# Two-layer forward pass: gated convolution, then rotary attention with paged cache

A Trainium2 kernel in Tile, and a series of changes to it. Each change is traced through the code, then its result is given.

The kernel streams 80 weight slabs through SBUF: DMA fills a "raw" tile, ScalarE writes its rounded part in hi, VectorE writes the remainder in lo, and TensorE sums three matmuls per slab and chunk into an "acc" PSUM tile (slabs 2 and 3 into a "big" one). Slabs 0 to 39 are the gated convolution layer and its output projection, and slabs 40 to 79 are attention and its output projection; each layer ends in a residual normalization held in xf. Work around the matmuls is registered with at(n, phase, f) and issued by begin(n) in a fixed order of phases ("peh" and "s2" by run between the matmuls), and the block runs under tc.manual_schedule(), so each engine takes its instructions in the order of the code. Tiles with one tag share bufs slots, so a first write waits for the last reader of the slot's earlier tile. Data dependences between engines and DMAs are carried by semaphores that the build derives from the tile accesses.

## The inputs

The reference program's inputs, by name, type and shape:

~~~text
x_prompt: float32 [1, 256, 1024]
x_sample: float32 [8, 1, 1024]
state_conv: float32 [1, 8, 2, 1024]
cache_k: float32 [1, 20, 128, 8, 128]
cache_v: float32 [1, 20, 128, 8, 128]
page_table: int32 [8, 2]
w_in_conv: float32 [1, 1024, 4096]
w_conv: float32 [1, 3, 1024]
w_out_conv: float32 [1, 1024, 1024]
w_in_attn: float32 [1, 1024, 4096]
w_out_attn: float32 [1, 1024, 1024]
ln_g: float32 [2, 1024]
ln_b: float32 [2, 1024]
~~~

## The kernel

This version passes the check below.

~~~python
import math
from contextlib import ExitStack
import numpy as np
import concourse.bass as bass
import concourse.bacc as bacc
import concourse.tile as tile
from concourse import bass_utils, mybir
F32 = mybir.dt.float32
F32R = mybir.dt.float32r
BF16 = mybir.dt.bfloat16
I32 = mybir.dt.int32
AF = mybir.ActivationFunctionType
ALU = mybir.AluOpType
AX = mybir.AxisListType
D = 1024
T = 256
B = 8
N = T + B
NB = 8
NPAGE = 20
ALPHA = math.sqrt(2.0)
EPS = 1e-5
WARM = 8
NU = 7
SCALE = 128.0 ** -0.5
C_W = 0
C_ST = 56
C_ID = C_ST + 128
C_COS = C_ID + 128
C_SIN = C_COS + N
C_END = C_SIN + N
SWAP = [(j + 16) % 32 for j in range(32)]
def build(tc, a):
    nc = tc.nc
    pe, act, dve, pool, sp = nc.tensor, nc.scalar, nc.vector, nc.gpsimd, nc.sync
    with ExitStack() as top:
        top.enter_context(tc.manual_schedule())
        cp = top.enter_context(tc.tile_pool(name="cp", bufs=1))
        wp = top.enter_context(tc.tile_pool(name="wp", bufs=1))
        kvp = top.enter_context(tc.tile_pool(name="kvp", bufs=8))
        lnp = top.enter_context(tc.tile_pool(name="lnp", bufs=1))
        psp = top.enter_context(tc.tile_pool(name="psp", bufs=1, space=bass.MemoryType.PSUM))
        def acc_tile():
            return psp.tile([128, 512], F32, tag="acc", bufs=3, name="acc")[:, 0:N + 2]
        def att_tile(nm):
            return psp.tile([128, 512], F32, tag="att", bufs=3, name=nm)
        def big_tile(nm):
            return psp.tile([128, 1024], F32, tag="big", name=nm)
        warm = cp.tile([128, 512], BF16, name="warm")
        pool.memset(warm, 0.0)
        wt = big_tile("warmp")
        for i in range(WARM):
            pe.matmul(wt[:, 0:512], warm[:, 0:128], warm, start=True, stop=True)
        xf = cp.tile([128, NB, N], F32, name="xf")
        pair = [[cp.tile([128, NB, N + 2], F32R, name=f"m{i}{c}") for c in "hl"] for i in range(2)]
        cst = cp.tile([128, C_END], F32, name="cst")
        idb = cp.tile([128, 256], BF16, name="idb")
        pt = cp.tile([1, 16], I32, name="pt")
        ident = cst[:, C_ID:C_ID + 128]
        def col(j, f):
            return cst[:, C_W + 8 * j + f:C_W + 8 * j + f + 1]
        raws, his, los = {}, {}, {}
        def load(n):
            raws[n] = wp.tile([128, 8, 128], F32, tag="raw", bufs=4, name=f"raw{n}")
            if n >= 4:
                sp.dma_start(raws[n], a["w"][n - 4])
        def hi(n, sl=np.s_[:, :, :]):
            if n not in his:
                his[n] = wp.tile([128, 8, 128], F32R, tag="hi", bufs=6, name=f"hi{n}")
            act.copy(his[n][sl], raws[n][sl])
        def lo(n, sl=np.s_[:, :, :]):
            if n not in los:
                los[n] = wp.tile([128, 8, 128], F32R, tag="lo", bufs=6, name=f"lo{n}")
            dve.tensor_sub(los[n][sl], raws[n][sl], his[n].bitcast(F32)[sl])
        def mm(acc, n, mv, ks, first=True, last=True):
            mh, ml = mv
            w = acc.shape[-1]
            for k in ks:
                wh, wl = his[n][:, k, :], los[n][:, k, :]
                pe.matmul(acc, wh, mh[:, k, 0:w], start=first and k == ks[0], stop=False)
                pe.matmul(acc, wh, ml[:, k, 0:w], start=False, stop=False)
                pe.matmul(acc, wl, mh[:, k, 0:w], start=False, stop=last and k == ks[-1])
        hooks = {}
        def at(n, phase, f, *args):
            hooks.setdefault((n, phase), []).append(lambda: f(*args))
        def run(n, phase):
            for f in hooks.pop((n, phase), []):
                f()
        hi_slot = {4: 3, 5: 3, 6: 4, 7: 4, 8: 5, 9: 5, 10: 6, 38: 34, 46: 43, 47: 45, 48: 46,
                   49: 46, 50: 47, 51: 48, 52: 48, 53: 49, 54: 49, 78: 74}
        lo_slot = {4: 3, 5: 3, 46: 45, 51: 49, 52: 49, 53: 50, 54: 50}
        for n in range(4, 80):
            hs = hi_slot.get(n, n - 5)
            ls = lo_slot.setdefault(n, hs + 1)
            late = "3" if 46 <= n < 50 else ""
            at(hs, "hi" + late, hi, n)
            at(ls, "lo" + late, lo, n)
            if n >= 8:
                at(max(lo_slot.get(n - 4, 0) + 1, 3) if n >= 8 else 3, "dma", load, n)
        def begin(n):
            for ph in ("dma", "pe", "s0", "hi", "lo", "s1", "hi3", "lo3"):
                run(n, ph)
        def x_split(k0, k1):
            act.copy(pair[0][0][:, k0:k1, 0:N], xf[:, k0:k1])
            dve.tensor_sub(pair[0][1][:, k0:k1, 0:N], xf[:, k0:k1],
                           pair[0][0].bitcast(F32)[:, k0:k1, 0:N])
        for i in range(4):
            load(i)
        act.dma_start(xf[:, 0], a["x"][:, 0])
        sp.dma_start(raws[0][:, 0:2], a["w0"][0, :, 0:2])
        sp.dma_start(raws[0][:, 2:4], a["w0"][0, :, 2:4])
        sp.dma_start(xf[:, 1], a["x"][:, 1])
        sp.dma_start(raws[0][:, 4:8], a["w0"][0, :, 4:8])
        for i in range(1, 4):
            sp.dma_start(xf[:, 2 * i:2 * i + 2], a["x"][:, 2 * i:2 * i + 2])
            sp.dma_start(raws[i][:, 0:4], a["w0"][i, :, 0:4])
            sp.dma_start(raws[i][:, 4:8], a["w0"][i, :, 4:8])
        sp.dma_start(cst[:, 0:C_ID], a["cst"][:, 0:C_ID])
        for n in range(4, 8):
            load(n)
        epst = cp.tile([128, 1], F32, name="epst")
        pool.memset(epst, EPS)
        dummy = cp.tile([128, 1], F32, name="dummy")
        def table(func):
            act.activation(dummy, epst, func)
        table(AF.Silu)
        hi(0, np.s_[:, 0:2, :])
        x_split(0, 1)
        lo(0, np.s_[:, 0:2, :])
        hi(0, np.s_[:, 2:4, :])
        lo(0, np.s_[:, 2:4, :])
        x_split(1, 2)
        hi(0, np.s_[:, 4:8, :])
        lo(0, np.s_[:, 4:8, :])
        for i in range(1, 4):
            x_split(2 * i, 2 * i + 2)
            for h in range(2):
                hi(i, np.s_[:, 4 * h:4 * h + 4, :])
                lo(i, np.s_[:, 4 * h:4 * h + 4, :])
        ones2 = cp.tile([128, 128], F32, name="ones2")
        pool.memset(ones2, 1.0 / 256)
        onem = cp.tile([128, 2, 32], F32, name="onem")
        pool.memset(onem[:, 0], -1.0 / 1024)
        pool.memset(onem[:, 1], 1.0 / 1024)
        sel = cp.tile([128, 4, 128], F32, name="sel")
        pool.memset(sel, 0.0)
        for j in range(4):
            pool.memset(sel[32 * j:32 * j + 1, j], 1.0)
        kv_tiles = {}
        KV = [("k", pg, b2) for pg in range(2) for b2 in range(2)] + \
             [("v", pg, b2) for pg in range(2) for b2 in range(2)]
        def kv_load(step, j):
            kind, pg, b2 = KV[step]
            i = 2 * (2 * j + b2) + pg
            t = kvp.tile([128, 8, 128], F32, tag="kv", name=f"kv{step}_{j}")
            kv_tiles[step, j] = t
            r = sp.value_load(pt[0:1, i:i + 1], min_val=0, max_val=NPAGE - 1)
            sp.dma_start(t, a["kc" if kind == "k" else "vc"][bass.ds(r, 1)].rearrange(
                "o p h t -> (o p) h t"))
        G = N // 4
        class Norm:
            def __init__(self, gi):
                self.gi = gi
            def t(self, nm, n=N):
                return lnp.tile([128, n], F32, tag=nm, name=f"{nm}{self.gi}")
            def evac(self, m, acc):
                x = xf[:, m]
                if m < 3:
                    dve.scalar_tensor_tensor(x, x, ALPHA, acc, ALU.mult, ALU.add)
                else:
                    dve.tensor_add(x, x, acc)
                if m == 1:
                    self.sr = self.t("sr")
                    pool.tensor_tensor(self.sr, xf[:, 0], xf[:, 1], ALU.add)
            def sums(self, m):
                self.square(m)
                if m < 7:
                    pool.tensor_tensor(self.sr, self.sr, xf[:, m], ALU.add)
            def square(self, m):
                if m == 0:
                    self.q = self.t("q")
                    act.activation(self.q, xf[:, 0], AF.Square)
                    return
                s = lnp.tile([128, N], F32, tag="sqm", bufs=2, name=f"sqm{m}{self.gi}")
                act.activation(s, xf[:, m], AF.Square)
                if m < 7:
                    pool.tensor_tensor(self.q, self.q, s, ALU.add)
                self.last_sq = s
            def shift_mm(self):
                self.p0 = att_tile("ln0")[:, 0:N]
                pe.matmul(self.p0, ones2, self.sr, start=True, stop=True)
            def shift_copy(self):
                self.s0 = self.t("s0")
                act.copy(self.s0, self.p0)
            def shift_ahead(self, m):
                dve.scalar_tensor_tensor(xf[:, m], xf[:, m], ALPHA, self.s0,
                                         ALU.mult, ALU.subtract)
            def shift_back(self):
                for m in range(3):
                    pool.tensor_tensor(xf[:, m], xf[:, m], self.s0, ALU.subtract)
                pool.tensor_tensor(self.sr, xf[:, 0], xf[:, 1], ALU.add)
                pool.tensor_tensor(self.sr, self.sr, xf[:, 2], ALU.add)
            def stats_mm(self):
                self.mean = att_tile("ln0")
                self.e2 = att_tile("ln1")
                def acc(p, w, src, first, last):
                    for j in range(4):
                        pe.matmul(p[32 * j:32 * j + 32, 0:G], w, src[:, G * j:G * j + G],
                                  start=first, stop=last)
                acc(self.mean, onem[:, 0], self.sr, True, False)
                acc(self.e2, onem[:, 1], self.q, True, False)
                acc(self.mean, onem[:, 0], xf[:, 7], False, True)
                acc(self.e2, onem[:, 1], self.last_sq, False, True)
            def stats(self):
                self.st = self.t("st", 2 * G)
                var = self.t("var", G)
                act.copy(self.st[:, 0:G], self.mean[:, 0:G])
                act.activation(var, self.mean[:, 0:G], AF.Square)
                dve.tensor_sub(var, self.e2[:, 0:G], var)
                act.activation(var, var, AF.Sqrt, bias=epst)
                dve.reciprocal(self.st[:, G:2 * G], var)
            def bcast_mm(self, c0, c1):
                ps = [att_tile(f"lnb{i}") for i in range(2)]
                w = G * (c1 - c0)
                for j in range(4):
                    pe.matmul(ps[j // 2][:, w * (j % 2):w * (j % 2) + w], sel[:, j],
                              self.st[:, G * c0:G * c1], start=True, stop=True)
                return ps
            def bcast(self, nm, ps, c, n):
                t = self.t(nm)
                for i in range(2):
                    act.copy(t[:, 2 * G * i:2 * G * i + 2 * G].rearrange("p (j r) -> p j r", j=2),
                             ps[i][:, 0:2 * n * G].rearrange("p (j r) -> p j r", j=2)[:, :, G * c:G * c + G])
                return t
            def gcol(self, m):
                return col(3 + 2 * self.gi, m)
            def bcol(self, m):
                return col(4 + 2 * self.gi, m)
        def out_proj(ln, n0, g):
            at(n0 + 3, "pe", ln.shift_mm)
            at(n0 + 3, "s0", ln.shift_copy)
            for m in range(3, 8):
                at(n0 + 3 + (m > 4), "s1", ln.shift_ahead, m)
            at(n0 + 3, "s1", ln.shift_back)
            for m in range(3):
                at(n0 + 4, "s1", ln.square, m)
            for m in range(3, 7):
                at(n0 + m + 1, "s1", ln.sums, m)
        def out_slabs(ln, n0, g):
            ln.acc = {}
            for m in range(2):
                begin(n0 + m)
                ln.acc[m] = acc_tile()[:, 0:N]
                mm(ln.acc[m], n0 + m, g, range(7), last=False)
            for m in range(2):
                mm(ln.acc[m], n0 + m, g, range(7, 8), first=False)
                at(n0 + 2, "s0", ln.evac, m, ln.acc[m])
            for m in range(2, 8):
                begin(n0 + m)
                ln.acc[m] = acc_tile()[:, 0:N]
                mm(ln.acc[m], n0 + m, g, range(8))
                if m < 7:
                    at(n0 + m + 1, "s0", ln.evac, m, ln.acc[m])
        ln = Norm(0)
        with tc.tile_pool(name="l0", bufs=2) as p0:
            st = cst[:, C_ST:C_ST + 128].rearrange("p (r f b) -> p r f b", r=2, f=8)
            cs = p0.tile([128, 8, 8], F32, bufs=1, name="cs")
            cs2 = p0.tile([128, 8, 8], F32, bufs=1, name="cs2")
            uo = p0.tile([128, 8, 10], F32, bufs=1, name="uo")
            g = pair[1]
            def bc(j):
                return cst[:, 8 * j:8 * j + 8].rearrange("p (f o) -> p f o", o=1).to_broadcast([128, 8, 8])
            def cs_prep():
                pool.tensor_tensor(cs, st[:, 0], bc(0), ALU.mult)
                pool.tensor_tensor(cs2, st[:, 1], bc(1), ALU.mult)
                pool.tensor_tensor(cs, cs, cs2, ALU.add)
            def tmp(nm, n=N):
                return p0.tile([128, n], F32, tag=nm, name=nm)
            h_t, up_t, conv_t, z_t, m_t = {}, {}, {}, {}, {}
            def u_mul(f, acc):
                up = up_t[f] = tmp("up", N + 2)
                pool.memset(up[:, 0:2], 0.0)
                dve.tensor_mul(up[:, 2:N + 2], acc, h_t[f])
                pool.tensor_copy(uo[:, f], up[:, T:N + 2])
            def conv(f):
                up = up_t[f]
                t1 = tmp("t1")
                pool.tensor_copy(t1[:, T:N], cs[:, f])
                t0 = tmp("t0", T)
                act.activation(t0, up[:, 0:T], AF.Copy, scale=col(0, f))
                dve.scalar_tensor_tensor(t1[:, 0:T], up[:, 1:T + 1], col(1, f), t0,
                                         ALU.mult, ALU.add)
                cv = conv_t[f] = tmp("cv")
                dve.scalar_tensor_tensor(cv, up[:, 2:N + 2], col(2, f), t1, ALU.mult, ALU.add)
            def gate(f, acc):
                m1 = m_t[f] = tmp("m1")
                dve.tensor_mul(m1, acc, conv_t[f])
                dve.tensor_mul(m1, m1, z_t[f])
            def g_split(f):
                act.copy(g[0][:, f, 0:N], m_t[f])
                dve.tensor_sub(g[1][:, f, 0:N], m_t[f], g[0].bitcast(F32)[:, f, 0:N])
            def evac0(part, f, acc, n):
                if part == 2:
                    h_t[f] = tmp("h")
                    at(n, "s0", act.copy, h_t[f], acc)
                elif part == 1:
                    at(n, "s0", u_mul, f, acc)
                    at(n, "s0" if n == 4 else "s1", conv, f)
                elif part == 3:
                    z_t[f] = tmp("zs")
                    at(n, "s0", act.activation, z_t[f], acc, AF.Silu)
                else:
                    at(n, "s0", gate, f, acc)
                    at(n, "s1", g_split, f)
            two = big_tile("acc2")
            accs = [acc_tile()[:, 0:N], acc_tile()[:, 0:N], two[:, 0:N], two[:, 512:512 + N]]
            cs_prep()
            for k in range(8):
                for s in range(4):
                    o = (k % 2) * 4 + s
                    wh, wl = his[k // 2][:, o, :], los[k // 2][:, o, :]
                    mh, ml = pair[0][0][:, k, 0:N], pair[0][1][:, k, 0:N]
                    pe.matmul(accs[s], wh, mh, start=k == 0, stop=False)
                    pe.matmul(accs[s], wh, ml, start=False, stop=False)
                    pe.matmul(accs[s], wl, mh, start=False, stop=k == 7)
            begin(3)
            ORDER = (2, 1, 3, 0)
            for s in range(4):
                evac0(ORDER[s], 0, accs[s], 4)
            def late_loads():
                sp.dma_start(cst[:, C_ID:C_END], a["cst"][:, C_ID:C_END])
                sp.dma_start(pt, a["pt"])
                sp.dma_start(idb, a["idb"])
            at(10, "dma", late_loads)
            for i in range(8):
                at(12 + i, "dma", kv_load, i // 4, i % 4)
            for n in range(4, 32):
                begin(n)
                acc = acc_tile()[:, 0:N]
                mm(acc, n, pair[0], range(8))
                evac0(ORDER[n % 4], n // 4, acc, n + 1)
            def cs_store():
                sp.dma_start(a["cs_o"], uo)
                sp.dma_start(a["st_o"], cst[:, C_ST + 64:C_ST + 128])
            at(34, "dma", cs_store)
            def cg_h(m):
                act.activation(pair[0][0][:, m, 0:N], xf[:, m], AF.Copy, scale=ln.gcol(m))
            def cg_l(m):
                dve.scalar_tensor_tensor(pair[0][1][:, m, 0:N], xf[:, m], ln.gcol(m),
                                         pair[0][0].bitcast(F32)[:, m, 0:N],
                                         ALU.mult, ALU.subtract)
            def gb_cols():
                gb = cst[:, C_W + 24:C_W + 40].rearrange("p (c f) -> p f c", c=2)
                act.copy(pair[0][0][:, :, N:N + 2], gb)
                dve.tensor_sub(pair[0][1][:, :, N:N + 2], gb, pair[0][0].bitcast(F32)[:, :, N:N + 2])
            at(33, "s1", gb_cols)
            at(33, "s1", table, AF.Sqrt)
            for m in range(3, 7):
                at(33 + m, "s1", cg_h, m)
                at(33 + m, "s1", cg_l, m)
            out_proj(ln, 32, g)
            for m in range(3):
                at(37 + m, "s1", cg_h, m)
                at(37 + m, "s1", cg_l, m)
            out_slabs(ln, 32, g)
            ln.evac(7, ln.acc[7])
            ln.sums(7)
            cg_h(7)
            cg_l(7)
        with tc.tile_pool(name="l1", bufs=1) as p1:
            x1 = pair[1]
            g = pair[0]
            cos = cst[:, C_COS:C_COS + N]
            sin = cst[:, C_SIN:C_SIN + N]
            qh = [p1.tile([128, N], F32, name=f"q{h}") for h in range(8)]
            kh = [p1.tile([128, N], F32, name=f"k{h}") for h in range(8)]
            qs = p1.tile([128, 8, 8], F32, name="qs")
            ks = p1.tile([128, 8, 8], F32, name="ks")
            vs = p1.tile([128, 8, 8], F32, name="vs")
            zs = p1.tile([128, 8, 8], F32, name="zs")
            os_ = p1.tile([128, 8, 8], F32, name="os_")
            zq = p1.tile([128, 264 + 2048], F32, name="zq")
            od = zq[:, 0:1024]
            pr = p1.tile([128, 4, 32], F32, name="pr")
            pd = p1.tile([128, 257], F32, name="pd")
            pm = [[p1.tile([128, 4, 32], F32, name=f"pm{b}{pg}") for pg in range(2)] for b in range(2)]
            own = p1.tile([128, 128], F32, name="own")
            dg = p1.tile([128, 128], F32, name="dg")
            dst = p1.tile([128, 4], F32, name="dst")
            onesf = p1.tile([128, 128], F32, name="onesf")
            def zero_fill():
                pool.memset(zq, 0.0)
                pool.memset(pr, 0.0)
                pool.memset(onesf, 1.0)
                for b in range(2):
                    for pg in range(2):
                        pool.memset(pm[b][pg], 0.0)
            rp = {}
            def q_evac(h, acc):
                act.copy(qh[h], acc[:, 0:N])
                pool.tensor_copy(qs[:, h], qh[h][:, T:N])
            def u_evac(h, acc):
                uv = u_t[h] = p1.tile([128, 2], F32, tag="uv", bufs=3, name="uv")
                dve.tensor_copy(uv, acc[:, N:N + 2])
                t2 = t2_t[h] = p1.tile([128, N], F32, tag="t2", bufs=2, name="t2")
                dve.scalar_tensor_tensor(t2, ln.nd, uv[:, 0:1], acc[:, 0:N], ALU.mult, ALU.add)
                dve.tensor_mul(t2, t2, ln.rs)
            def u_fin(h):
                act.activation(qh[h], t2_t[h], AF.Identity, bias=u_t[h][:, 1:2])
                pool.tensor_copy(qs[:, h], qh[h][:, T:N])
            u_t, t2_t = {}, {}
            def rp_tile(w, q4):
                if (w, q4) not in rp:
                    rp[w, q4] = p1.tile([128, N], F32, tag="rp", bufs=3, name="rp")
                return rp[w, q4]
            def k_evac(h, acc):
                i = h % 4
                act.copy(kh[h], acc)
                act.copy(rp_tile(1, h // 4)[32 * i:32 * i + 32, :], acc[0:32, :])
            def q_rows(h):
                i = h % 4
                act.copy(rp_tile(0, h // 4)[32 * i:32 * i + 32, :], qh[h][0:32, :])
            def rope(w, q4):
                r = rp[w, q4]
                s = p1.tile([128, N], F32, tag="rsh", name="rsh")
                dve.stream_shuffle(s, r, SWAP)
                dve.tensor_mul(r, r, cos)
                dve.tensor_mul(s, s, sin)
                dve.tensor_add(r, r, s)
            def rows_back(w, h):
                i = h % 4
                t = (qh, kh)[w][h]
                act.copy(t[0:32, :], rp[w, h // 4][32 * i:32 * i + 32, :])
                if w:
                    pool.tensor_copy(ks[:, h], t[:, T:N])
            def qs_rope():
                q_ = qs.rearrange("p h b -> p (h b)")[0:32, :]
                t = p1.tile([32, 64], F32, name="qsr")
                dve.stream_shuffle(t, q_, SWAP)
                dve.tensor_scalar(q_, q_, cos[0:32, T:T + 1], None, ALU.mult)
                dve.scalar_tensor_tensor(q_, t, sin[0:32, T:T + 1], q_, ALU.mult, ALU.add)
            def k_store(h):
                sp.dma_start(a["k_o"][h], kh[h])
            vh, vt = {}, {}
            def v_evac(h, acc):
                vh[h] = p1.tile([128, N], F32, tag="vh", bufs=2, name="vh")
                act.copy(vh[h], acc)
                pool.tensor_copy(vs[:, h], vh[h][:, T:N])
            def v_store(h):
                sp.dma_start(a["v_o"][h], vh[h])
            v_ps = {}
            def v_tr(h):
                t = v_ps[h] = att_tile("vtp")
                for i in range(2):
                    pe.transpose(t[:, 128 * i:128 * i + 128], vh[h][:, 128 * i:128 * i + 128], ident)
            def v_cp(h):
                vt[h] = p1.tile([128, 256], F32, tag="vt", bufs=2, name="vt")
                act.copy(vt[h], v_ps[h][:, 0:256])
            P_t, PT_t, s_ps, pt_ps, o_ps = {}, {}, {}, {}, {}
            def s_mm(h):
                s = s_ps[h] = att_tile("s")
                i_, mk = idb[:, 0:128], idb[:, 128:256]
                pe.matmul(s[:, 0:128], qh[h][:, 0:128], kh[h][:, 0:128], start=True, stop=False)
                pe.matmul(s[:, 0:128], i_, mk, start=False, stop=True)
                pe.matmul(s[:, 128:384], qh[h][:, 128:256], kh[h][:, 0:256], start=True, stop=False)
                pe.matmul(s[:, 256:384], i_, mk, start=False, stop=True)
            def s_soft(h):
                s = s_ps[h]
                P = P_t[h] = p1.tile([128, 384], F32, tag="P", bufs=2, name="P")
                mx = p1.tile([128, 8], F32, tag="mx", bufs=2, name="mx")
                for i, sl in enumerate((np.s_[:, 0:128], np.s_[:, 128:384])):
                    dve.tensor_reduce(mx[:, i:i + 1], s[sl], AX.X, ALU.max, negate=True)
                dve.tensor_scalar(mx[:, 2:4], mx[:, 0:2], SCALE, None, ALU.mult)
                for i, sl in enumerate((np.s_[:, 0:128], np.s_[:, 128:384])):
                    act.activation(P[sl], s[sl], AF.Exp, bias=mx[:, 2 + i:3 + i], scale=SCALE,
                                   accum_out=mx[:, 4 + i:5 + i])
                dve.reciprocal(mx[:, 6:8], mx[:, 4:6])
                for i, sl in enumerate((np.s_[:, 0:128], np.s_[:, 128:384])):
                    dve.tensor_scalar(P[sl], P[sl], mx[:, 6 + i:7 + i], None, ALU.mult)
            def p_tr(h):
                t = pt_ps[h] = att_tile("pt")
                P = P_t[h]
                for i in range(3):
                    pe.transpose(t[:, 128 * i:128 * i + 128], P[:, 128 * i:128 * i + 128], ident)
            def p_cp(h):
                PT_t[h] = p1.tile([128, 384], F32, tag="PT", bufs=2, name="PT")
                act.copy(PT_t[h], pt_ps[h][:, 0:384])
            def pv(h):
                t = o_ps[h] = att_tile("o")
                PT = PT_t[h]
                pe.matmul(t[:, 0:256], vt[h][:, 0:128], PT[:, 0:256], start=True, stop=False)
                pe.matmul(t[:, 128:256], vt[h][:, 128:256], PT[:, 256:384], start=False, stop=True)
            def o_cp(h):
                act.copy(qh[h][:, 0:T], o_ps[h][:, 0:T])
            sd = [None]
            def slots(ap, b2):
                return ap[:, :, 8 * b2:8 * b2 + 8]
            def jhc(ap, b2):
                return ap.rearrange("p h (j c) -> p j h c", c=2)[:, :, :, b2]
            def zq_fill():
                for b2 in range(2):
                    dv = zq[:, 264 * b2:264 * b2 + 2048].rearrange("p (j r) -> p j r", r=512)[:, :, 0:264] \
                        .rearrange("p j (h r) -> p j h r", r=33)[:, :, :, 0]
                    dve.tensor_copy(dv, jhc(qs, b2))
            def qk(step):
                _, pg, b2 = KV[step]
                if step == 0:
                    sd[0] = big_tile("sd")
                s = sd[0]
                for h in range(8):
                    for j in range(4):
                        o = j * 512 + b2 * 256 + h * 32
                        pe.matmul(s[32 * j:32 * j + 32, 128 * pg:128 * pg + 128], zq[:, o:o + 32],
                                  kv_tiles[step, j][:, h, :],
                                  start=b2 == 0 and h == 0, stop=b2 == 1 and h == 7)
            def own_score():
                for b2 in range(2):
                    dve.tensor_mul(slots(pr, b2), jhc(qs, b2), jhc(ks, b2))
            def own_mm():
                pe.matmul(sd[0][:, 256:257], pr.rearrange("p j r -> p (j r)"), onesf[:, 0:1],
                          start=True, stop=True)
            def soft_d():
                s = sd[0][:, 0:257]
                dve.tensor_reduce(dst[:, 0:1], s, AX.X, ALU.max, negate=True)
                dve.tensor_scalar(dst[:, 1:2], dst[:, 0:1], SCALE, None, ALU.mult)
                act.activation(pd, s, AF.Exp, bias=dst[:, 1:2], scale=SCALE, accum_out=dst[:, 2:3])
                dve.reciprocal(dst[:, 3:4], dst[:, 2:3])
                dve.tensor_scalar(pd, pd, dst[:, 3:4], None, ALU.mult)
                dve.tensor_scalar(dg, ident, pd[:, 256:257], None, ALU.mult)
            pdt = [None]
            def pd_tr():
                t = pdt[0] = att_tile("pdt")
                for pg in range(2):
                    pe.transpose(t[:, 128 * pg:128 * pg + 128], pd[:, 128 * pg:128 * pg + 128], ident)
                pe.matmul(t[:, 256:384], onesf, dg, start=True, stop=True)
            def pd_cp():
                t = pdt[0]
                for b2 in range(2):
                    for pg in range(2):
                        sv = t[:, 128 * pg:128 * pg + 128].rearrange("p (j r) -> p j r", r=32)
                        act.copy(slots(pm[b2][pg], b2), slots(sv, b2))
                act.copy(own, t[:, 256:384])
            dps = [None]
            def pvd(step):
                _, pg, b2 = KV[step]
                if step == 4:
                    dps[0] = big_tile("dps")
                for c in range(2):
                    for j in range(4):
                        pe.matmul(dps[0][32 * j:32 * j + 32, 512 * c:512 * c + 512],
                                  pm[b2][pg][:, j, :],
                                  kv_tiles[step, j].rearrange("p h t -> p (h t)")[:, 512 * c:512 * c + 512],
                                  start=step == 4, stop=step == 7)
            def od_copy():
                dve.tensor_copy(od[:, 0:512], dps[0][:, 0:512])
                act.copy(od[:, 512:1024], dps[0][:, 512:1024])
            def od_tr():
                t = dps[0] = big_tile("odt")
                for h in range(8):
                    pe.transpose(t[:, 128 * h:128 * h + 128], od[:, 128 * h:128 * h + 128], ident)
            def os_fin():
                t = dps[0]
                tt = p1.tile([128, 8, 8], F32, name="tt")
                ow = own.rearrange("p (j r) -> p j r", r=32)
                for b2 in range(2):
                    dve.tensor_mul(jhc(tt, b2), slots(ow, b2), jhc(vs, b2))
                for h in range(8):
                    src = t[:, 128 * h:128 * h + 128].rearrange("p (j c r) -> p j c r", c=4, r=8)[:, :, 0:2, h]
                    dve.tensor_add(os_[:, h].rearrange("p (j c) -> p j c", c=2), src,
                                   tt[:, h].rearrange("p (j c) -> p j c", c=2))
            late = {"n": 0}
            g_t = {}
            def z_evac(f, acc):
                z = p1.tile([128, N], F32, tag="z", bufs=2, name="z")
                act.activation(z, acc, AF.Silu)
                if late["n"]:
                    n_ = N
                    pool.tensor_copy(qh[f][:, T:N], os_[:, f])
                else:
                    n_ = T
                    pool.tensor_copy(zs[:, f], z[:, T:N])
                gt = p1.tile([128, N], F32, tag="gt", bufs=2, name="gt")
                g_t[f] = gt[:, 0:n_]
                dve.tensor_mul(gt[:, 0:n_], z[:, 0:n_], qh[f][:, 0:n_])
            def g_split(f):
                n_ = g_t[f].shape[-1]
                act.copy(g[0][:, f, 0:n_], g_t[f])
                dve.tensor_sub(g[1][:, f, 0:n_], g_t[f], g[0].bitcast(F32)[:, f, 0:n_])
            def g_batch(nf):
                gt = p1.tile([128, 8, 8], F32, name="gtb")
                dve.tensor_mul(gt[:, 0:nf], os_[:, 0:nf], zs[:, 0:nf])
                act.copy(g[0][:, 0:nf, T:N], gt[:, 0:nf])
                dve.tensor_sub(g[1][:, 0:nf, T:N], gt[:, 0:nf], g[0].bitcast(F32)[:, 0:nf, T:N])
                late["n"] = nf
            def x1_mul(m):
                dve.tensor_mul(xf[:, m], xf[:, m], ln.rs)
            def x1_affine(m):
                c = xf[:, m]
                act.activation(c, c, AF.Identity, bias=ln.bcol(m), scale=ln.gcol(m))
                act.copy(x1[0][:, m, 0:N], c)
            def x1_low(m):
                dve.tensor_sub(x1[1][:, m, 0:N], xf[:, m], x1[0].bitcast(F32)[:, m, 0:N])
            S = 40
            for h in range(8):
                at(S + 8 + h // 2, "s1", q_rows, h)
            for w, q4, n in ((0, 0, 10), (0, 1, 12), (1, 0, 12), (1, 1, 16)):
                at(S + n, "s1", rope, w, q4)
                for i in range(4):
                    at(S + n + 1, "s1", rows_back, w, 4 * q4 + i)
            for h in range(8):
                at(S + (15 if h < 4 else 19) + h % 4, "dma", k_store, h)
                at(S + 18 + h, "dma", v_store, h)
            at(S + 1, "s1", zero_fill)
            at(S + 8, "s1", qs_rope)
            at(S + 8, "s1", zq_fill)
            for i, n in enumerate((10, 11, 13, 15)):
                at(S + n, "pe", qk, i)
            at(S + 14, "s1", table, AF.Exp)
            at(S + 18, "s1", own_score)
            at(S + 19, "pe", own_mm)
            at(S + 19, "s1", soft_d)
            at(S + 20, "pe", pd_tr)
            at(S + 20, "s1", pd_cp)
            for st_, n in ((2, 11), (3, 12), (4, 14), (5, 16), (6, 22), (7, 23)):
                for j in range(4):
                    at(S + n + j // 2, "dma", kv_load, st_, j)
            for i, n in enumerate((21, 22, 24, 26)):
                at(S + n, "pe", pvd, 4 + i)
            at(S + 26, "s1", od_copy)
            at(S + 27, "pe", od_tr)
            at(S + 27, "s1", os_fin)
            at(S + 28, "s1", g_batch, 4)
            for h in range(8):
                n = S + 16 + h
                at(n, "pe", s_mm, h)
                at(n, "s1", s_soft, h)
                at(n + 1, "peh", p_tr, h)
                at(n + 1, "peh", v_tr, h)
                at(n + 1, "s2", p_cp, h)
                at(n + 1, "s2", v_cp, h)
                at(n + 2, "pe", pv, h)
                at(n + 2, "s0", o_cp, h)
            ac2 = [acc_tile() for _ in range(2)]
            begin(40)
            mm(ac2[0], 40, pair[0], range(0, 3), last=False)
            ln.stats_mm()
            ln.stats()
            mm(ac2[0], 40, pair[0], range(3, 7), first=False, last=False)
            begin(41)
            mm(ac2[1], 41, pair[0], range(0, 2), last=False)
            ps = ln.bcast_mm(0, 2)
            ln.nd = ln.bcast("n", ps, 0, 2)
            ln.rs = ln.bcast("r", ps, 1, 2)
            for m in range(8):
                pool.tensor_tensor(xf[:, m], xf[:, m], ln.nd, ALU.add)
            mm(ac2[1], 41, pair[0], range(2, 7), first=False, last=False)
            for i in range(2):
                mm(ac2[i], 40 + i, pair[0], range(7, 8), first=False)
                at(42, "s0", u_evac, i, ac2[i])
                at(42, "s1", u_fin, i)
            for j in range(4):
                n = 42 + j
                for m in (2 * j, 2 * j + 1):
                    if j:
                        at(n, "s1", x1_low, m - 2)
                for m in ((0, 1, 2, 3), (4, 5), (6, 7), ())[j]:
                    at(n, "s1", x1_mul, m)
                for m in (2 * j, 2 * j + 1):
                    at(n, "s1", x1_affine, m)
            for m in (6, 7):
                at(46, "s1", x1_low, m)
            for i in range(2, 32):
                n = S + i
                begin(n)
                mv = pair[0] if i < NU else x1
                acc = acc_tile()
                if i >= NU:
                    acc = acc[:, 0:N]
                mm(acc, n, mv, range(0, 4), last=False)
                run(n, "peh")
                run(n, "s2")
                mm(acc, n, mv, range(4, 8), first=False)
                h = i % 8
                if i < NU:
                    at(n + 1, "s0", u_evac, h, acc)
                    at(n + 1, "s1", u_fin, h)
                elif i < 8:
                    at(n + 1, "s0", q_evac, h, acc)
                elif i < 16:
                    at(n + 1, "s0", k_evac, h, acc)
                elif i < 24:
                    at(n + 1, "s0", v_evac, h, acc)
                else:
                    at(n + 1, "s0", z_evac, h, acc)
                    at(n + 1, "s1", g_split, h)
            ln = Norm(1)
            at(S + 33, "s1", table, AF.Sqrt)
            out_proj(ln, 72, g)
            out_slabs(ln, 72, g)
            ln.evac(7, ln.acc[7])
            ln.sums(7)
            ln.stats_mm()
            ln.stats()
            nd = ln.bcast("n", ln.bcast_mm(0, 1), 0, 1)
            rs = ln.bcast("r", ln.bcast_mm(1, 2), 0, 1)
            for m in range(8):
                c = xf[:, m]
                (pool if m > 4 else dve).tensor_tensor(c, c, nd, ALU.add)
            for m in range(8):
                c = xf[:, m]
                dve.tensor_mul(c, c, rs)
                act.activation(c, c, AF.Identity, bias=ln.bcol(m), scale=ln.gcol(m))
                if m % 2:
                    sp.dma_start(a["y_o"][:, m - 1:m + 1], xf[:, m - 1:m + 1])
def kernel(x_prompt, x_sample, state_conv, cache_k, cache_v, page_table,
           w_in_conv, w_conv, w_out_conv, w_in_attn, w_out_attn, ln_g, ln_b):
    f32 = np.float32
    H, Dh = 8, 128
    def fm(v):
        return v.reshape(v.shape[0], NB, 128).transpose(2, 1, 0)
    def slabs(w):
        return w.reshape(NB, 128, -1, 128).transpose(2, 1, 0, 3)
    x = fm(np.concatenate([np.asarray(x_prompt)[0], np.asarray(x_sample)[:, 0]], 0))
    wc = slabs(np.asarray(w_in_conv)[0])
    order = [part * 8 + f for f in range(8) for part in (2, 1, 3, 0)]
    w = np.concatenate([wc[order], slabs(np.asarray(w_out_conv)[0]),
                        slabs(np.asarray(w_in_attn)[0]), slabs(np.asarray(w_out_attn)[0])], 0)
    w0 = w[:4].transpose(2, 1, 0, 3).reshape(4, 2, 128, 4, 128).transpose(0, 2, 1, 3, 4) \
        .reshape(4, 128, 8, 128)
    inv = (np.float32(500000.0) ** (-np.arange(16, dtype=f32) * f32(2.0) / f32(32))).astype(f32)
    pos = np.concatenate([np.arange(T), np.full(B, T)]).astype(f32)
    ang = (pos[None, :] * inv[:, None]).astype(f32)
    cos, sin = np.cos(ang).astype(f32), np.sin(ang).astype(f32)
    cosp = np.tile(cos, (8, 1))
    sinp = np.tile(np.concatenate([-sin, sin], 0), (4, 1))
    wv = np.asarray(w_conv)[0]
    lg, lb = np.asarray(ln_g), np.asarray(ln_b)
    cw = np.concatenate([fm(v[None])[:, :, 0] for v in
                         (wv[0], wv[1], wv[2], lg[0], lb[0], lg[1], lb[1])], 1)
    stc = np.asarray(state_conv)[0]
    stp = np.concatenate([fm(stc[:, r]).reshape(128, 64) for r in range(2)], 1)
    cst = np.concatenate([cw, stp, np.eye(128, dtype=f32), cosp, sinp], 1)
    bf = mybir.dt.np(BF16)
    mask = np.where(np.arange(128)[None, :] > np.arange(128)[:, None], f32(-3e38), f32(0))
    idb = np.concatenate([np.eye(128, dtype=f32), mask], 1).astype(bf)
    ins = {
        "x": x, "w0": w0, "w": w[4:], "cst": cst, "idb": idb,
        "pt": np.asarray(page_table).reshape(1, 16),
        "kc": np.asarray(cache_k)[0].transpose(0, 3, 2, 1),
        "vc": np.asarray(cache_v)[0],
    }
    ins = {k: np.ascontiguousarray(v) for k, v in ins.items()}
    outs = {"y_o": (128, NB, N), "cs_o": (128, 8, 10), "st_o": (128, 64),
            "k_o": (8, 128, N), "v_o": (8, 128, N)}
    nc = bacc.Bacc("TRN2", target_bir_lowering=False, num_devices=1)
    a = {k: nc.dram_tensor(k, v.shape, mybir.dt.from_np(v.dtype), kind="ExternalInput").ap()
         for k, v in ins.items()}
    a.update({k: nc.dram_tensor(k, s, F32, kind="ExternalOutput").ap() for k, s in outs.items()})
    with tile.TileContext(nc) as tc:
        build(tc, a)
    r = bass_utils.run_bass_kernel_spmd(nc, [ins], core_ids=[0]).results[0]
    y = r["y_o"].transpose(2, 1, 0).reshape(N, D)
    cs = r["cs_o"].transpose(2, 1, 0).reshape(10, D)
    s1 = r["st_o"].reshape(128, 8, 8).transpose(2, 1, 0).reshape(B, D)
    ko, vo = (r[n].transpose(2, 0, 1) for n in ("k_o", "v_o"))
    c_ = np.ascontiguousarray
    return (c_(y[:T].reshape(1, T, D)), c_(y[T:].reshape(B, 1, D)),
            c_(cs[0:2].reshape(1, 1, 2, D)),
            c_(np.stack([s1, cs[2:]], 1).reshape(1, B, 2, D)),
            c_(ko[:T].reshape(1, 1, 2, 128, H, Dh)), c_(vo[:T].reshape(1, 1, 2, 128, H, Dh)),
            c_(ko[T:].reshape(1, B, 1, H, Dh)), c_(vo[T:].reshape(1, B, 1, H, Dh)))
~~~

## The check

Each version is built for the chip and then run in the instruction-level simulator with its race detector on. The run must end, and the outputs must be finite and agree with the reference within bounds. A version can fail by a data race (a PSUM bank conflict among them), a semaphore race, a deadlock, NaN or inf, wrong values, a read of memory that it has not written, or a refusal by the build. The simulator fills memory that was never written with NaN and refuses most reads of bytes that still belong to an earlier tile. Tile gives a tile its slot at its first write; tiles of one tag take their slots in the order in which the code first writes them, while other ready work may be reordered; a deadlock over slots is found when the kernel is built.

## Change 1, to the kernel above

~~~diff
--- before.py
+++ after.py
@@ -401,7 +401,7 @@
                 pool.tensor_copy(qs[:, h], qh[h][:, T:N])
             def u_evac(h, acc):
                 uv = u_t[h] = p1.tile([128, 2], F32, tag="uv", bufs=3, name="uv")
-                dve.tensor_copy(uv, acc[:, N:N + 2])
+                act.copy(uv, acc[:, N:N + 2])
                 t2 = t2_t[h] = p1.tile([128, N], F32, tag="t2", bufs=2, name="t2")
                 dve.scalar_tensor_tensor(t2, ln.nd, uv[:, 0:1], acc[:, 0:N], ALU.mult, ALU.add)
                 dve.tensor_mul(t2, t2, ln.rs)
@@ -411,7 +411,7 @@
             u_t, t2_t = {}, {}
             def rp_tile(w, q4):
                 if (w, q4) not in rp:
-                    rp[w, q4] = p1.tile([128, N], F32, tag="rp", bufs=3, name="rp")
+                    rp[w, q4] = p1.tile([128, N], F32, tag="rp", bufs=2, name="rp")
                 return rp[w, q4]
             def k_evac(h, acc):
                 i = h % 4
~~~

This change moves the copy of uv in u_evac from VectorE to ScalarE and reduces the "rp" tag from three buffers to two. Two things are to be checked: whether uv is written from acc[:, N:N + 2] before scalar_tensor_tensor and u_fin read it, and whether every rp tile's last read in rows_back comes ahead of the first write that reuses its slot.

`act.copy(uv, acc[:, N:N + 2])` stands ahead of scalar_tensor_tensor in u_evac, and u_fin runs in the later phase "s1". Both readers depend on the uv write, and with `bufs=3` the slot of uv h was last read three heads earlier. The copy's new engine is harmless.

The first three "rp" tiles are first written in this order: (0, 0) by q_rows(0) in begin(48) "s1"; (1, 0) by k_evac(0) in begin(49) "s0"; (0, 1) by q_rows(4) in begin(50) "s1". With `bufs=2` the first two hold both slots. Tile (0, 0) is last read by rows_back(0, 0) to rows_back(0, 3) in begin(51), and (1, 0) by rows_back(1, h) in begin(53).

q_rows and rows_back are both `act.copy`. tc.manual_schedule() keeps the code's order, and the PSUM page of the Trainium skill says that ScalarE's queue is strict FIFO. So q_rows(4) waits for a slot that only a copy behind it on the same queue can free. k_evac(2) and hi(56) in begin(51) stay behind it too, so the "acc" and "raw" slots run out: a deadlock.

Verdict: it deadlocks.

Result: the version deadlocked.

~~~text
DeadlockException: Deadlock detected!
Tile rp_2273 (needed by I-2274, InstTensorCopy from kernel.py::422) is waiting for a slot of tag 'rp' (without tag= or offset=, a tile's tag is its name) of pool 'l1' (bufs=2); all of that tag's slots are held by rp_2154, rp_2191.
Tile acc_2563 (needed by I-2564, InstMatmult from kernel.py::80) is waiting for a slot of tag 'acc' (without tag= or offset=, a tile's tag is its name) of pool 'psp' (bufs=3); all of that tag's slots are held by acc_2281, acc_2376, acc_2463.
Tile raw60_2488 (needed by I-2489, InstDMACopy from kernel.py::66) is waiting for a slot of tag 'raw' of pool 'wp' (bufs=4); all of that tag's slots are held by raw56_2230, raw57_2306, raw58_2308, raw59_2401.
If the tiles on a line above must be live at the same time, raise bufs= for their tag or give some of them another tag.
[cut]
~~~

## Change 2, to the kernel above

~~~diff
--- before.py
+++ after.py
@@ -118,25 +118,13 @@
         sp.dma_start(cst[:, 0:C_ID], a["cst"][:, 0:C_ID])
         for n in range(4, 8):
             load(n)
-        epst = cp.tile([128, 1], F32, name="epst")
-        pool.memset(epst, EPS)
-        dummy = cp.tile([128, 1], F32, name="dummy")
-        def table(func):
-            act.activation(dummy, epst, func)
-        table(AF.Silu)
-        hi(0, np.s_[:, 0:2, :])
-        x_split(0, 1)
-        lo(0, np.s_[:, 0:2, :])
-        hi(0, np.s_[:, 2:4, :])
-        lo(0, np.s_[:, 2:4, :])
-        x_split(1, 2)
-        hi(0, np.s_[:, 4:8, :])
-        lo(0, np.s_[:, 4:8, :])
-        for i in range(1, 4):
-            x_split(2 * i, 2 * i + 2)
-            for h in range(2):
-                hi(i, np.s_[:, 4 * h:4 * h + 4, :])
-                lo(i, np.s_[:, 4 * h:4 * h + 4, :])
+        for i in range(4):
+            for sl in ((np.s_[:, 0:4, :], np.s_[:, 4:8, :]) if i == 0 else (np.s_[:, :, :],)):
+                k0 = 2 * i + (1 if sl[1].start else 0)
+                k1 = k0 + 1 if i == 0 else k0 + 2
+                x_split(k0, k1)
+                hi(i, sl)
+                lo(i, sl)
         ones2 = cp.tile([128, 128], F32, name="ones2")
         pool.memset(ones2, 1.0 / 256)
         onem = cp.tile([128, 2, 32], F32, name="onem")
@@ -146,6 +134,11 @@
         pool.memset(sel, 0.0)
         for j in range(4):
             pool.memset(sel[32 * j:32 * j + 1, j], 1.0)
+        epst = cp.tile([128, 1], F32, name="epst")
+        pool.memset(epst, EPS)
+        dummy = cp.tile([128, 1], F32, name="dummy")
+        def table(func):
+            act.activation(dummy, epst, func)
         kv_tiles = {}
         KV = [("k", pg, b2) for pg in range(2) for b2 in range(2)] + \
              [("v", pg, b2) for pg in range(2) for b2 in range(2)]
~~~

This change rewrites the startup splits of xf and raws as one loop with larger slices, drops the early table(AF.Silu), and moves epst, dummy and table below the constant memsets. Two things are to be checked: whether the k0, k1 and sl values cover every part of pair[0], his and los for weights 0 to 3, and whether epst is written before any activation reads it.

For i = 0 the loop takes sl 0:4 and 4:8. `sl[1].start` is 0 and then 4, so k0 is 0 and then 1, and k1 is k0 + 1. For i = 1 to 3 sl is the whole tile, its start is None, and x_split gets (2, 4), (4, 6), (6, 8). Together x_split writes chunks 0 to 7 of both tiles of pair[0], and hi and lo write blocks 0:4 and 4:8 of weight 0 and all eight blocks of weights 1 to 3. The first matmuls index `o = (k % 2) * 4 + s` in his[k // 2], so they read only those blocks, and each whole-tile hi waits for both DMA halves of raws[i].

`pool.memset(epst, EPS)` now follows the constant memsets. Its readers are table(AF.Sqrt) in begin(33), the later table hooks, and `bias=epst` in stats; all come after it in the code and depend on its write. The dropped table(AF.Silu) wrote only dummy, which nobody reads. The ScalarE page of the Trainium skill says the back end places a table load before each activation needing one, so Silu's results stay the same.

Verdict: it passes the check.

Result: the version passed the check.

## Change 3, on top of change 2

~~~diff
--- before.py
+++ after.py
@@ -92,13 +92,12 @@
         for n in range(4, 80):
             hs = hi_slot.get(n, n - 5)
             ls = lo_slot.setdefault(n, hs + 1)
-            late = "3" if 46 <= n < 50 else ""
-            at(hs, "hi" + late, hi, n)
-            at(ls, "lo" + late, lo, n)
+            at(hs, "hi", hi, n)
+            at(ls, "lo", lo, n)
             if n >= 8:
                 at(max(lo_slot.get(n - 4, 0) + 1, 3) if n >= 8 else 3, "dma", load, n)
         def begin(n):
-            for ph in ("dma", "pe", "s0", "hi", "lo", "s1", "hi3", "lo3"):
+            for ph in ("dma", "pe", "s0", "hi", "lo", "s1"):
                 run(n, ph)
         def x_split(k0, k1):
             act.copy(pair[0][0][:, k0:k1, 0:N], xf[:, k0:k1])
@@ -106,15 +105,13 @@
                            pair[0][0].bitcast(F32)[:, k0:k1, 0:N])
         for i in range(4):
             load(i)
-        act.dma_start(xf[:, 0], a["x"][:, 0])
-        sp.dma_start(raws[0][:, 0:2], a["w0"][0, :, 0:2])
-        sp.dma_start(raws[0][:, 2:4], a["w0"][0, :, 2:4])
+        sp.dma_start(xf[:, 0], a["x"][:, 0])
+        sp.dma_start(raws[0][:, 0:4], a["w0"][0, :, 0:4])
         sp.dma_start(xf[:, 1], a["x"][:, 1])
         sp.dma_start(raws[0][:, 4:8], a["w0"][0, :, 4:8])
         for i in range(1, 4):
             sp.dma_start(xf[:, 2 * i:2 * i + 2], a["x"][:, 2 * i:2 * i + 2])
-            sp.dma_start(raws[i][:, 0:4], a["w0"][i, :, 0:4])
-            sp.dma_start(raws[i][:, 4:8], a["w0"][i, :, 4:8])
+            sp.dma_start(raws[i], a["w0"][i])
         sp.dma_start(cst[:, 0:C_ID], a["cst"][:, 0:C_ID])
         for n in range(4, 8):
             load(n)
@@ -212,18 +209,15 @@
                 dve.tensor_sub(var, self.e2[:, 0:G], var)
                 act.activation(var, var, AF.Sqrt, bias=epst)
                 dve.reciprocal(self.st[:, G:2 * G], var)
-            def bcast_mm(self, c0, c1):
-                ps = [att_tile(f"lnb{i}") for i in range(2)]
-                w = G * (c1 - c0)
+            def bcast_mm(self, c):
+                p = att_tile(f"lnb{c}")
                 for j in range(4):
-                    pe.matmul(ps[j // 2][:, w * (j % 2):w * (j % 2) + w], sel[:, j],
-                              self.st[:, G * c0:G * c1], start=True, stop=True)
-                return ps
-            def bcast(self, nm, ps, c, n):
-                t = self.t(nm)
-                for i in range(2):
-                    act.copy(t[:, 2 * G * i:2 * G * i + 2 * G].rearrange("p (j r) -> p j r", j=2),
-                             ps[i][:, 0:2 * n * G].rearrange("p (j r) -> p j r", j=2)[:, :, G * c:G * c + G])
+                    pe.matmul(p[:, G * j:G * j + G], sel[:, j], self.st[:, G * c:G * c + G],
+                              start=True, stop=True)
+                return p[:, 0:N]
+            def bcast(self, c, p):
+                t = self.t("nr"[c])
+                act.copy(t, p)
                 return t
             def gcol(self, m):
                 return col(3 + 2 * self.gi, m)
@@ -394,7 +388,7 @@
                 pool.tensor_copy(qs[:, h], qh[h][:, T:N])
             def u_evac(h, acc):
                 uv = u_t[h] = p1.tile([128, 2], F32, tag="uv", bufs=3, name="uv")
-                dve.tensor_copy(uv, acc[:, N:N + 2])
+                act.copy(uv, acc[:, N:N + 2])
                 t2 = t2_t[h] = p1.tile([128, N], F32, tag="t2", bufs=2, name="t2")
                 dve.scalar_tensor_tensor(t2, ln.nd, uv[:, 0:1], acc[:, 0:N], ALU.mult, ALU.add)
                 dve.tensor_mul(t2, t2, ln.rs)
@@ -585,10 +579,9 @@
                 act.copy(g[0][:, 0:nf, T:N], gt[:, 0:nf])
                 dve.tensor_sub(g[1][:, 0:nf, T:N], gt[:, 0:nf], g[0].bitcast(F32)[:, 0:nf, T:N])
                 late["n"] = nf
-            def x1_mul(m):
-                dve.tensor_mul(xf[:, m], xf[:, m], ln.rs)
-            def x1_affine(m):
+            def x1_scale(m):
                 c = xf[:, m]
+                dve.tensor_mul(c, c, ln.rs)
                 act.activation(c, c, AF.Identity, bias=ln.bcol(m), scale=ln.gcol(m))
                 act.copy(x1[0][:, m, 0:N], c)
             def x1_low(m):
@@ -641,9 +634,9 @@
             mm(ac2[0], 40, pair[0], range(3, 7), first=False, last=False)
             begin(41)
             mm(ac2[1], 41, pair[0], range(0, 2), last=False)
-            ps = ln.bcast_mm(0, 2)
-            ln.nd = ln.bcast("n", ps, 0, 2)
-            ln.rs = ln.bcast("r", ps, 1, 2)
+            nd_ps, rs_ps = ln.bcast_mm(0), ln.bcast_mm(1)
+            ln.nd = ln.bcast(0, nd_ps)
+            ln.rs = ln.bcast(1, rs_ps)
             for m in range(8):
                 pool.tensor_tensor(xf[:, m], xf[:, m], ln.nd, ALU.add)
             mm(ac2[1], 41, pair[0], range(2, 7), first=False, last=False)
@@ -651,17 +644,9 @@
                 mm(ac2[i], 40 + i, pair[0], range(7, 8), first=False)
                 at(42, "s0", u_evac, i, ac2[i])
                 at(42, "s1", u_fin, i)
-            for j in range(4):
-                n = 42 + j
-                for m in (2 * j, 2 * j + 1):
-                    if j:
-                        at(n, "s1", x1_low, m - 2)
-                for m in ((0, 1, 2, 3), (4, 5), (6, 7), ())[j]:
-                    at(n, "s1", x1_mul, m)
-                for m in (2 * j, 2 * j + 1):
-                    at(n, "s1", x1_affine, m)
-            for m in (6, 7):
-                at(46, "s1", x1_low, m)
+            for m in range(8):
+                at(42 + m // 2, "s1", x1_scale, m)
+                at(43 + m // 2, "s1", x1_low, m)
             for i in range(2, 32):
                 n = S + i
                 begin(n)
@@ -694,8 +679,8 @@
             ln.sums(7)
             ln.stats_mm()
             ln.stats()
-            nd = ln.bcast("n", ln.bcast_mm(0, 1), 0, 1)
-            rs = ln.bcast("r", ln.bcast_mm(1, 2), 0, 1)
+            nd = ln.bcast(0, ln.bcast_mm(0))
+            rs = ln.bcast_mm(1)
             for m in range(8):
                 c = xf[:, m]
                 (pool if m > 4 else dve).tensor_tensor(c, c, nd, ALU.add)
~~~

This change merges startup DMAs, folds the late split phases into "hi" and "lo", broadcasts each norm statistic through one PSUM tile, moves the uv copy to ScalarE, and joins x1_mul with x1_affine. Two things are to be checked: whether bcast_mm's "att" tiles keep their values until their last read, including rs in PSUM, and whether x1_scale and x1_low finish each x1 slice before its matmuls.

"att" has three slots, taken in turn by p0, mean, e2, lnb0 and lnb1. p0 was last read by shift_copy, in begin(35) or, in the last norm, begin(75); mean and e2 are last read in stats, ahead of the reciprocal that fills st. Both reused slots are thus freed by earlier work. Each bcast_mm writes four disjoint blocks of G = 66 columns, 264 of a bank's 512. By the PSUM page of the Trainium skill a new start clears bits, not data, so the blocks survive. In the first norm both tiles are copied into "n" and "r" before begin(42), and the next att_tile is s_mm(0) in begin(56). In the last norm no att_tile follows rs. Its readers are VectorE multiplies with c in SBUF, while the GpSimd adds use nd, which is copied to SBUF.

x1_scale(m) runs in 42 + m // 2, so x1[0] is written in 42 to 45; x1_low follows one begin later, in 43 to 46. The matmuls switch to x1 at i = NU = 7, n = 47, after begin(46). The old readers of pair[1] are slabs 32 to 39, all ahead of begin(42). The merged loads fill the same bytes that the startup splits read, the uv copy still stands ahead of both its readers, and the splits of 46 to 49 keep their begins, after the matmuls of n - 6.

Verdict: it passes the check.

Result: the version passed the check.

## Change 4, on top of change 3

~~~diff
--- before.py
+++ after.py
@@ -86,9 +86,9 @@
         def run(n, phase):
             for f in hooks.pop((n, phase), []):
                 f()
-        hi_slot = {4: 3, 5: 3, 6: 4, 7: 4, 8: 5, 9: 5, 10: 6, 38: 34, 46: 43, 47: 45, 48: 46,
-                   49: 46, 50: 47, 51: 48, 52: 48, 53: 49, 54: 49, 78: 74}
-        lo_slot = {4: 3, 5: 3, 46: 45, 51: 49, 52: 49, 53: 50, 54: 50}
+        hi_slot = {4: 3, 5: 3, 6: 4, 7: 4, 8: 5, 9: 5, 10: 6, 38: 34, 46: 43, 47: 44, 48: 45,
+                   49: 46, 50: 47, 51: 47, 52: 48, 78: 74}
+        lo_slot = {4: 3}
         for n in range(4, 80):
             hs = hi_slot.get(n, n - 5)
             ls = lo_slot.setdefault(n, hs + 1)
~~~

This change edits the hi_slot and lo_slot tables, so that several weights among 5 and 46 to 54 are split at different iterations and the dependent loads move with them. Two things are to be checked: whether each hi and lo write is placed after the matmuls that last read its slot, and whether every load(n) comes after lo(n - 4) and before hi(n).

Both split tags have `bufs=6`, so weight n takes the slot of n - 6. The table now gives hi(47) to hi(54) the iterations 44, 45, 46, 47, 47, 48, 48 and 49, and lo follows one later; lo(46) moves to 44. The slots belong to 41 to 48, and to 40 for lo(46). The last matmuls of weights 40 and 41 precede begin(42), and 42 to 48 are read in their own iterations. The tightest pairs, such as hi(53) in begin(48) against mm of 47, are one iteration apart. lo(5) moves to begin(4), ahead of mm of 5, and takes the sixth, unused slot. All first writes stay in rising n.

load(n) is registered at `lo_slot.get(n - 4, 0) + 1`, so it always stands one begin after lo(n - 4), the last reader of the raw slot. Against hi(n): load(9) is in 5 with hi(9) in 5; load(50) to load(55) are in 45, 46, 47, 48, 49 and 49, with hi in 47, 47, 48, 48, 49 and 50. Where the numbers are equal, begin runs "dma" before "hi", so the split waits on a load already issued. No wait points forward.

Verdict: it passes the check.

Result: the version passed the check.

## Change 5, on top of change 3

~~~diff
--- before.py
+++ after.py
@@ -86,9 +86,9 @@
         def run(n, phase):
             for f in hooks.pop((n, phase), []):
                 f()
-        hi_slot = {4: 3, 5: 3, 6: 4, 7: 4, 8: 5, 9: 5, 10: 6, 38: 34, 46: 43, 47: 45, 48: 46,
-                   49: 46, 50: 47, 51: 48, 52: 48, 53: 49, 54: 49, 78: 74}
-        lo_slot = {4: 3, 5: 3, 46: 45, 51: 49, 52: 49, 53: 50, 54: 50}
+        hi_slot = {4: 3, 5: 3, 6: 4, 7: 4, 8: 5, 9: 5, 10: 6, 38: 34, 46: 43, 47: 44, 48: 45,
+                   49: 46, 50: 47, 51: 47, 52: 48, 78: 74}
+        lo_slot = {4: 3}
         for n in range(4, 80):
             hs = hi_slot.get(n, n - 5)
             ls = lo_slot.setdefault(n, hs + 1)
@@ -97,7 +97,7 @@
             if n >= 8:
                 at(max(lo_slot.get(n - 4, 0) + 1, 3) if n >= 8 else 3, "dma", load, n)
         def begin(n):
-            for ph in ("dma", "pe", "s0", "hi", "lo", "s1"):
+            for ph in ("dma", "pe", "s0", "hi", "lo", "s1", "hi3", "lo3"):
                 run(n, ph)
         def x_split(k0, k1):
             act.copy(pair[0][0][:, k0:k1, 0:N], xf[:, k0:k1])
@@ -105,8 +105,9 @@
                            pair[0][0].bitcast(F32)[:, k0:k1, 0:N])
         for i in range(4):
             load(i)
-        sp.dma_start(xf[:, 0], a["x"][:, 0])
-        sp.dma_start(raws[0][:, 0:4], a["w0"][0, :, 0:4])
+        act.dma_start(xf[:, 0], a["x"][:, 0])
+        sp.dma_start(raws[0][:, 0:2], a["w0"][0, :, 0:2])
+        sp.dma_start(raws[0][:, 2:4], a["w0"][0, :, 2:4])
         sp.dma_start(xf[:, 1], a["x"][:, 1])
         sp.dma_start(raws[0][:, 4:8], a["w0"][0, :, 4:8])
         for i in range(1, 4):
~~~

This change edits hi_slot and lo_slot, adds the "hi3" and "lo3" phases to begin, loads xf[:, 0] from the ScalarE queue, and divides the raws[0][:, 0:4] load in two. Two things are to be checked: whether every hook registered by at is run by begin ahead of the matmuls needing it, and whether hi(0) and x_split(0, 1) wait for all the DMAs that fill their inputs.

`at(hs, "hi", hi, n)` and `at(ls, "lo", lo, n)` register the splits of 4 to 79 under phases that begin still lists. For "hi3" and "lo3" `hooks.pop((n, phase), [])` finds nothing and returns an empty list. "peh" and "s2" are run by name between the two mm calls. begin is called for 3 to 79, so no hook is skipped. The new tables put lo(47) to lo(54) in 45, 46, 47, 48, 48, 49, 49 and 50, ahead of mm of the same weight, and lo(5) in 4. Their hi calls stand one begin earlier, and those of 47 to 54 take the slots of n - 6 under `bufs=6`, each after mm of n - 6; hi(53) in begin(48), for one, follows mm of 47. load(9) falls in 5, load(53) in 48 and load(54) in 49, in "dma", ahead of "hi" in the same begin.

`act.dma_start(xf[:, 0], a["x"][:, 0])` fills the chunk that both instructions of x_split(0, 1) read; they wait for that DMA's semaphore, whichever queue issued it. hi(0) with sl 0:4 reads 2,048 bytes per partition, 1,024 from each of the two raws[0] loads, so it depends on both; lo(0) reads the same bytes. Every input has landed before use.

Verdict: it passes the check.

Result: the version passed the check.
